# A change to a kernel

A Trainium2 kernel in raw Bass. Each change is traced through the code before it is run; then its result is given, and at the end why.

## The inputs

From the reference program:

~~~python
D_MODEL = 1024
BATCH = 1
SEQ = 512
DEPTH = 2
DEC_BATCH = 8
DEC_SEQ = 1
PAST_LEN = 512
PAGE_SIZE = 128
N_A_LAYERS = DEPTH // 2
N_B_LAYERS = DEPTH - N_A_LAYERS
SSM_EXPAND = 2
SSM_WIDTH = SSM_EXPAND * D_MODEL
SSM_GROUP = 16
SSM_GROUPS = SSM_WIDTH // SSM_GROUP
SSM_STATE = 64
SSM_CHUNK = 128
DT_MIN = 0.001
DT_MAX = 0.1
HEAD_DIM = 64
N_HEADS = D_MODEL // HEAD_DIM
ATTN_WIDTH = N_HEADS * HEAD_DIM
DILATION_GROUPS = ((128, 1), (512, 4), (2048, 16))
N_GROUPS = len(DILATION_GROUPS)
MAX_WINDOW = max(w for w, _ in DILATION_GROUPS)
ALIBI_MAX_EXP = 8.0
RMS_EPS = 1e-6
NEG_INF = -1e30
kernel_name = 'yoco_s5_dilated_alibi_step'
~~~

The reference program's inputs, by name, type and shape:

~~~text
x_prompt: float32 [1, 512, 1024]
x_sample: float32 [8, 1, 1024]
state_s5_re: float32 [1, 8, 128, 64]
state_s5_im: float32 [1, 8, 128, 64]
cache_kv: float32 [8, 512, 2, 16, 64]
a_norm_pre: float32 [1, 1024]
a_w_in: float32 [1, 1024, 4096]
a_lam_re: float32 [1, 128, 64]
a_lam_im: float32 [1, 128, 64]
a_log_dt: float32 [1, 128]
a_b_re: float32 [1, 128, 64, 16]
a_b_im: float32 [1, 128, 64, 16]
a_c_re: float32 [1, 128, 16, 64]
a_c_im: float32 [1, 128, 16, 64]
a_d: float32 [1, 2048]
a_w_glu: float32 [1, 2048, 4096]
a_b_glu: float32 [1, 4096]
a_w_out: float32 [1, 2048, 1024]
a_norm_post: float32 [1, 1024]
kv_norm: float32 [1024]
w_kv: float32 [1024, 2048]
b_norm_pre: float32 [1, 1024]
b_w_in: float32 [1, 1024, 4096]
b_w_out: float32 [1, 1024, 1024]
b_norm_post: float32 [1, 1024]
~~~

## The kernel

This version passes the check below. Parts that the changes do not touch are left out, as marked.

~~~python
import math
from contextlib import ExitStack
import concourse.bass as bass
from concourse import mybir
F32 = mybir.dt.float32
F32R = mybir.dt.float32r
ALU = mybir.AluOpType
ACT = mybir.ActivationFunctionType
AX_X = mybir.AxisListType.X
P = 128
D = 1024
DT = D // P
W2 = 2048
WT = W2 // P
SEQ = 512
NS = 8
TOK = SEQ + NS
CUTS = ((0, 256), (256, TOK))
G = 128
NP = G // 2
CH = 16
ST = 64
# ... lines 23 to 33 stand in the diff
HD = 64
SLOPE = [[2.0 ** (-8.0 * (g * N_HEADS + h + 1) / 48) for h in range(N_HEADS)] for g in range(3)]
class Memory:
    def __init__(self, nc):
# ... lines 38 to 40 left out
    def at(self, name, shape, offset, dtype=F32):
        size = 4
        for n in shape[1:]:
            size *= n
        size = (size + 31) // 32 * 32
        assert self.base + offset + size <= self.end, (name, offset, size, self.end - self.base)
        return self.nc.alloc_sbuf_tensor_at(name, shape, dtype, offset=self.base + offset), offset + size
class Dense:
    def __init__(self, nc, mem, name, units, first):
        def sem(x):
            return nc.alloc_semaphore(f"{name}_{x}")
        self.nc = nc
        self.mem = mem
        self.units = units
        self.first = first
# ... lines 56 to 63 left out
    def split_hi(self, act, n, s, turn):
        act.wait_ge(self.landed[s], 16 * (turn + 1))
        act.wait_ge(self.unit_read, n + 1)
        act.activation(self.mem.wh[s][:, :, :], self.mem.raw[s][:, :, :], ACT.Copy).then_inc(self.hi_ready, 1)
    def split_lo(self, pool, n, s):
        pool.wait_ge(self.hi_ready, n + 1)
        pool.tensor_tensor(self.mem.wl[s][:, :, :], self.mem.raw[s][:, :, :],
                           self.mem.wh[s][:, :, :].bitcast(F32), ALU.subtract).then_inc(self.lo_ready, 1)
# ... lines 72 to 75 left out
    def load_first(self, sp, before=None, total=0):
        for n in range(2):
            if before:
                sp.wait_ge(before.lo_ready, total + n + 1)
            sp.dma_start(self.mem.raw[n][:, :, :], self.first[n]).then_inc(self.landed[n], 16)
# ... lines 81 to 83 left out
    def split_hi_first(self, act, before=None, total=0):
        for n in range(2):
            act.wait_ge(self.landed[n], 16)
            if before:
                act.wait_ge(before.unit_read, total + n + 1)
            act.activation(self.mem.wh[n][:, :, :], self.mem.raw[n][:, :, :], ACT.Copy).then_inc(self.hi_ready, 1)
# ... lines 90 to 98 left out
    def products(self, a, s, xh, xl, k0, first, last, wait_block=None):
        nc, mem = self.nc, self.mem
        for k in range(8):
            if wait_block:
                wait_block(k0 + k)
            terms = ((mem.wh, xh), (mem.wh, xl), (mem.wl, xh))
# ... lines 105 to 111 left out
        nc, mem = self.nc, self.mem
# ... lines 113 to 137 left out
def cols(i, n=P):
    return bass.ds(i * n, n)
# ... lines 140 to 152 left out
def plan(nc):
    mem = Memory(nc)
    o = 0
    mem.ident, o = mem.at("ident", [P, P], o)
    mem.ones, o = mem.at("ones", [P, P], o)
    mem.vec, o = mem.at("vec", [P, NVEC], o)
    mem.cst, o = mem.at("cst", [P, 8], o)
    o = 2048
    mem.xT, o = mem.at("xT", [P, DT, TOK], o)
    mem.acth_at = o
    mem.acth, o = mem.at("act_hi", [P, WT, TOK], o, F32R)
    mem.actl_at = o
    mem.actl, o = mem.at("act_lo", [P, WT, TOK], o, F32R)
    mem.ring_at = o
    mem.raw, mem.wh, mem.wl = [], [], []
    for s in range(2):
        t, o = mem.at(f"raw{s}", [P, 8, P], o)
        mem.raw.append(t)
    for s in range(2):
        t, o = mem.at(f"w_hi{s}", [P, 8, P], o, F32R)
        mem.wh.append(t)
        t, o = mem.at(f"w_lo{s}", [P, 8, P], o, F32R)
        mem.wl.append(t)
    mem.rest = o
    return mem
def setup(nc, mem, ten, dram):
    R = mem.rest
    mem.XH, o = mem.at("XH", [P, 2, NP, YC], R)
    mem.Ct, o = mem.at("Ct", [P, 2, NP, CH], o)
# ... lines 182 to 188 stand in the diff
    mem.p1_at = o
    a = mem.acth_at
    xtok, a = mem.at("xtok", [P, SEQ // P, D], a)
    crow, a = mem.at("crow", [P, 2, 8, P], mem.acth_at + DT * TOK * 4)
    h0row, a = mem.at("h0row", [NP, 2, NS, P], a)
    assert a <= mem.actl_at
    mem.norm_a = nm = Norm(nc, mem, "norm_a", mem.actl_at + DT * TOK * 4)
    xsam, a = mem.at("xsam", [NS, D], nm.end)
    vrow, a = mem.at("vrow", [NVEC, P], mem.p1_at)
    lam, a = mem.at("lam", [NP, 2, P], a)
    ldt, a = mem.at("ldt", [NP, 2], a)
    dtr, a = mem.at("dtr", [NP, 2], a)
# ... lines 201 to 204 left out
    acc, aux = mem.acc, mem.aux
    w_in = blocks(ten["a_w_in"][0, :, :])
    mem.u_proj = dn = Dense(nc, mem, "u_proj", 1, [w_in[:, :, cols(n)] for n in range(2)])
    with ExitStack() as ctx:
        def sem(x):
            return nc.alloc_semaphore(f"setup_{x}")
# ... lines 211 to 247 left out
        def _(pool):
            pool.memset(mem.ident[:, :], 0.0).then_inc(masks, 1)
            pool.memset(mem.ones[:, :], 1.0)
            pool.memset(mem.cst[:, :], EPS)
            pool.memset(mem.XH[:, :, :, 0], 0.0).then_inc(masks, 1)
# ... lines 253 to 257 left out
        def _(pe):
# ... lines 259 to 266 left out
            for f in range(DT):
# ... lines 268 to 271 left out
                nc.tensor.transpose(acc[f % 2][:, SEQ:SEQ + NS], xsam[:, P * f:P * f + P],
                                    mem.ident[0:NS, 0:NS]).then_inc(full, 1)
            pe.wait_ge(v_in, 16 * 7)
            nc.tensor.transpose(aux[3][:, 0:NVEC], vrow[:, :], mem.ident[0:NVEC, 0:NVEC]).then_inc(full, 1)
# ... lines 276 to 295 left out
        def _(act):
# ... lines 297 to 302 left out
            for f in range(DT):
                act.wait_ge(full, f + 1)
                act.activation(mem.xT[:, f, :], acc[f % 2][:, 0:TOK], ACT.Copy).then_inc(x_moved, 1)
# ... lines 306 to 312 left out
        def _(v):
# ... lines 314 to 385 left out
            for r in range(4):
                v.wait_ge(full, 10 + r)
                pairs = slice(NP // 2 * (r % 2), NP // 2 * (r % 2) + NP // 2)
                v.tensor_copy(mem.Ct[:, r // 2, pairs, :], aux[2 + r % 2][:, :].rearrange("p (c o) -> p c o", o=CH)).then_inc(free, 1)
# ... lines 390 to 392 left out
class Norm:
    def __init__(self, nc, mem, name, at):
        def sem(x):
            return nc.alloc_semaphore(f"{name}_{x}")
        self.nc, self.mem, self.name = nc, mem, name
# ... lines 398 to 405 left out
        self.root, at = mem.at(f"{name}_root", [P, TOK], at)
        self.rstd, at = mem.at(f"{name}_rstd", [P, TOK], at)
# ... lines 408 to 416 left out
    def add(self, pe, f, q, first=False, last=False):
# ... lines 418 to 432 left out
    def apply(self, v, gains, first, n0=0):
        mem = self.mem
        def low(f):
            v.wait_ge(self.act_hi, n0 + f + 1)
            v.tensor_tensor(mem.actl[:, first + f, :], self.tmp[f % 2][:, :],
                            mem.acth[:, first + f, :].bitcast(F32), ALU.subtract).then_inc(self.act_lo, 1)
# ... lines 439 to 447 left out
    def apply_tile(self, v, gains, first, f, n0):
        mem = self.mem
# ... lines 450 to 452 left out
        v.tensor_tensor(mem.actl[:, first + f, :], self.tmp[f % 2][:, :],
                        mem.acth[:, first + f, :].bitcast(F32), ALU.subtract).then_inc(self.act_lo, 1)
        v.wait_ge(self.act_lo, n0 + f + 1)
    def apply_tile_hi(self, act, first, f, n0):
        act.wait_ge(self.scaled, n0 + f + 1)
        act.activation(self.mem.acth[:, first + f, :], self.tmp[f % 2][:, :], ACT.Copy).then_inc(self.act_hi, 1)
    def apply_hi(self, act, first, n0=0):
        for f in range(DT):
            act.wait_ge(self.scaled, n0 + f + 1)
            act.activation(self.mem.acth[:, first + f, :], self.tmp[f % 2][:, :], ACT.Copy).then_inc(self.act_hi, 1)
# ... lines 463 to 468 stand in the diff
    for s in range(2):
        t, o = mem.at(f"Ux{s}", [P, BG, UC], o)
        U.append(t)
    ust = []
    for s in range(2):
        t, o = mem.at(f"u_out{s}", [P, TOK], o)
# ... lines 475 to 483 stand in the diff
    for s in range(2):
        t, a = mem.at(f"b_tab{s}", [P, BP, 2, P], a)
        tab.append(t)
    assert a <= mem.ring_at
    aux = mem.aux
    su, w = dram["u"], blocks(ten["a_w_in"][0, :, :])
    su_p = su[:, 0:SEQ].rearrange("(g i) (j c) -> j i g c", i=CH, j=L)
    su_s = su[:, SEQ:TOK].rearrange("(g i) s -> i g s", i=CH)
    with ExitStack() as ctx:
        def sem(x):
            return nc.alloc_semaphore(f"states_{x}")
        dn = mem.u_proj
        mem.z_proj = nxt = Dense(nc, mem, "z_proj", 1, [w[:, :, W2 + P * n:W2 + P * n + P] for n in range(2)])
        zeroed = sem("zeroed")
        u_copied, u_stored = sem("u_copied"), sem("u_stored")
        chunks_stored = [sem("chunks_stored0"), sem("chunks_stored1")]
        U_in = [sem("U_in0"), sem("U_in1")]
# ... lines 501 to 507 stand in the diff
        def _(sp):
            def load(b):
                for i in range(2):
                    dn.load(sp, 2 * b + i, i, w[:, :, cols(2 * b + i)])
# ... lines 512 to 518 stand in the diff
                    sp.dma_start(su[cols(2 * b + i), :], ust[i][:, :]).then_inc(u_stored, 16)
                sp.wait_ge(u_stored, 32 * b + 64)
# ... lines 521 to 529 stand in the diff
            sp.wait_ge(zeroed, 2)
            load(1)
            store_and_gather(0, 0, 0)
            def batch(b, q, h):
# ... lines 534 to 536 left out
            paired(sp, 2, NB, batch)
            nxt.load_first(sp, dn, WT)
            store_chunks(NB - 2, 0, NB // 2 - 1)
            store_and_gather(NB - 1, 1, NB // 2 - 1)
            store_chunks(NB - 1, 1, NB // 2 - 1)
            for s in range(2):
                sp.wait_ge(chunks_stored[s], 16 * (NB // 2) + 16)
        @block.gpsimd
        def _(pool):
            for s in range(2):
                pool.memset(U[s][:, :, :], 0.0).then_inc(zeroed, 1)
# ... lines 548 to 552 left out
        def _(act):
            def copy_u(m, i, b):
                dn.wait_tile(act, m)
                act.wait_ge(u_stored, 32 * b + 32)
                act.activation(ust[i][:, :], columns(mem.acc[i]), ACT.Copy).then_inc(u_copied, 1)
                act.wait_ge(u_copied, m + 1)
                act.sem_inc(dn.acc_free[i], 1)
            def copy_tab(b):
                for r in range(4):
                    act.wait_ge(tr_full, 4 * b + r + 1)
                    act.activation(tabT[:, 2 * r:2 * r + 2, :, :],
                                   aux[r % 2][:, :].rearrange("p (c z m) -> p c z m", c=2, z=2),
                                   ACT.Copy).then_inc(tr_free, 1)
# ... lines 566 to 575 stand in the diff
                    copy_u(2 * b - 2 + i, i, b - 1)
                    dn.split_hi(act, 2 * b + i, i, b)
                if not first:
                    copy_x(b - 2)
                copy_tab(b - 1)
            batch(1, 1, 0, True)
            paired(act, 2, NB, batch)
            for i in range(2):
                copy_u(WT - 2 + i, i, NB - 1)
            nxt.split_hi_first(act, dn, WT)
            copy_x(NB - 2)
            copy_tab(NB - 1)
            copy_x(NB - 1)
        @block.vector
        def _(v):
            v.sem_inc(mul_done, 1)
# ... lines 592 to 598 stand in the diff
                    return mem.cb[:, :, z, cols(b, BP)].rearrange("p j c -> p c j").unsqueeze(3).broadcast_to([P, BP, L, CH])
                def inp(z):
                    return mem.Bt[:, z, cols(b, BP), :].unsqueeze(2).broadcast_to([P, BP, L, CH])
                for z in range(2):
# ... lines 603 to 606 left out
                    v.tensor_tensor(tab[:, :, z, :], t1[:, :, :, :].rearrange("p c j i -> p c (j i)"),
                                    t2[:, :, :, :].rearrange("p c j i -> p c (j i)"),
                                    ALU.subtract if z == 0 else ALU.add).then_inc(mul_done, 1)
                v.wait_ge(mul_done, 6 * b + 7)
                for e in range(2):
                    q = slice(64 * e, 64 * e + 64)
                    v.tensor_copy(cbd[q, :, 0, e, :], mem.Ct[q, 0, cols(b, BP), :])
                    ins = v.tensor_scalar(cbd[q, :, 1, e, :], mem.Ct[q, 1, cols(b, BP), :], -1.0, None, ALU.mult)
                ins.then_inc(tab_ready, 1)
            def copy_k(b):
                v.wait_ge(k_full, b + 1)
                for t in range(2):
                    ins = v.scalar_tensor_tensor(mem.kts[:, bass.ds(2 * b + t, 1), 0:P].rearrange("p o k -> p (o k)"), skip[:, :], mem.vec[:, bass.ds(V_D + 2 * b + t, 1)],
                                                 aux[2][:, P * t:P * t + P], ALU.mult, ALU.add)
                ins.then_inc(k_moved, 1)
            def batch(b, q, h, first=False):
                if not first:
# ... lines 624 to 629 stand in the diff
        @block.tensor
        def _(pe):
            pe.sem_inc(x_full, 8)
            pe.sem_inc(x_free, 2)
            pe.sem_inc(tr_free, 2)
            def tables(b, tab):
                pe.wait_ge(tab_ready, b + 1)
                pe.wait_ge(x_free, 4 * b + 2)
# ... lines 638 to 644 left out
                for r in range(4):
                    pe.wait_ge(tr_free, 4 * b + r + 1)
                    for c in range(2):
                        for z in range(2):
                            ins = nc.tensor.transpose(aux[r % 2][:, 256 * c + P * z:256 * c + P * z + P],
                                                      tab[:, 2 * r + c, z, :], mem.ident[:, :])
                    ins.then_inc(tr_full, 1)
            def inputs(b, s, turn):
                pe.wait_ge(U_in[s], 160 * turn + 160)
                pe.wait_ge(tr_free, 4 * b + 6)
                pe.wait_ge(k_moved, b + 1)
                for r in range(4):
                    pe.wait_ge(x_free, 4 * b + r + 1)
# ... lines 658 to 666 stand in the diff
                for i in range(2):
                    dn.tile(pe, 2 * b + i, i, b, mem.acth, mem.actl)
            def batch(b, q, h):
                u_tiles(b)
# ... lines 671 to 676 left out
            paired(pe, 2, NB, batch)
            inputs(NB - 1, 1, NB // 2 - 1)
def c_table(mem, v, b, t1, t2, out, mul, n):
# ... lines 680 to 683 left out
    for z in range(2):
# ... lines 685 to 689 left out
        if z == 0:
            v.tensor_tensor(out[:, :, 0, :], a, d, ALU.subtract).then_inc(mul, 1)
        else:
            v.scalar_tensor_tensor(out[:, :, 1, :], a, -1.0, d, ALU.mult, ALU.subtract).then_inc(mul, 1)
    v.wait_ge(mul, 6 * n + 7)
def gate_and_scan(nc, mem, ten, dram):
    o = mem.scan_at
    zst = []
# ... lines 698 to 704 stand in the diff
    s1, o = mem.at("state_t1", [P, NS, NP], o)
    s2, o = mem.at("state_t2", [P, NS, NP], o)
# ... lines 707 to 718 stand in the diff
        def sem(x):
            return nc.alloc_semaphore(f"scan_{x}")
# ... lines 721 to 727 stand in the diff
        def _(sp):
            for s in range(2):
                sp.sem_inc(z_stored[s], 16)
            def store(m, i):
                sp.wait_ge(z_copied, m + 1)
                sp.dma_start(dram["z"][cols(m), :], zst[i][:, :]).then_inc(z_stored[i], 16)
# ... lines 734 to 736 left out
            paired(sp, 2, WT, tile)
# ... lines 738 to 747 left out
            for s in range(2):
                sp.wait_ge(z_stored[s], 16 * (WT // 2) + 16)
# ... lines 750 to 753 left out
        def _(act):
            def silu(m, i, h):
                dn.wait_tile(act, m)
                act.wait_ge(z_stored[i], 16 * h + 16)
                act.activation(zst[i][:, :], columns(mem.acc[i]), ACT.Silu).then_inc(z_copied, 1)
# ... lines 759 to 762 left out
                dn.split_hi(act, m, i, h)
            paired(act, 2, WT, tile)
            for i in range(2):
                silu(WT - 2 + i, i, WT // 2 - 1)
# ... lines 767 to 785 stand in the diff
                ins.then_inc(fin, 1)
                v.wait_ge(fin, count[0])
            hr, hi = (mem.XH[:, z, :, C_FIRST:C_LAST].rearrange("p c s -> p s c") for z in range(2))
# ... lines 789 to 801 stand in the diff
            for r in range(5):
                n = min(4, 18 - 4 * r)
                v.wait_ge(s_full, r + 1)
                v.tensor_copy(rows[:, 4 * r:4 * r + n, :],
                              aux[r % 4][0:NP, 0:P * n].rearrange("p (s m) -> p s m", m=P)).then_inc(s_free, 1)
        @block.tensor
        def _(pe):
            dn.start(pe)
            paired(pe, 0, WT, lambda m, a, h: dn.tile(pe, m, a, h, mem.acth, mem.actl))
            pe.wait_ge(ended, 1)
            flat = so[:, :, :, :].rearrange("p z s c -> p (z s) c")
            for r in range(5):
                if r == 4:
                    pe.wait_ge(s_free, 1)
                for q in range(4 * r, min(4 * r + 4, 18)):
                    ins = nc.tensor.transpose(aux[r % 4][0:NP, P * (q % 4):P * (q % 4) + P], flat[:, q, :], mem.ident[:, :])
                ins.then_inc(s_full, 1)
def outputs(nc, mem, ten, dram):
    o = mem.p3_at
# ... lines 821 to 829 stand in the diff
    for s in range(2):
        t, o = mem.at(f"c_tab{s}", [P, BP, 2, P], o)
        C8.append(t)
    C8 = [mem.C_early] + [C8[b % 2] for b in range(1, NB)]
    U = mem.U_early + [U[b % 2] for b in range(2, NB)]
    w_glu = blocks(ten["a_w_glu"][0, :, :])
    mem.glu = nxt = Dense(nc, mem, "glu", 2, [w_glu[:, 8 * n:8 * n + 8, W2:W2 + P] for n in range(2)])
    assert o <= mem.rest
    acc, aux = mem.acc, mem.aux
    with ExitStack() as ctx:
        def sem(x):
            return nc.alloc_semaphore(f"outputs_{x}")
        t_full, t_moved = sem("toeplitz_full"), sem("toeplitz_moved")
        U_in = [sem("U_in0"), sem("U_in1")]
        y_full, y_moved = sem("y_full"), sem("y_moved")
# ... lines 845 to 850 stand in the diff
            for b in range(2, NB):
                if b >= 4:
                    sp.wait_ge(y_full, 4 * b - 4)
                sp.dma_start(U[b][:, :, :], dram["u_chunks"][b, :, :, :]).then_inc(U_in[b % 2], 16)
            sp.wait_ge(mul, 6 * (NB - 1) + 1)
# ... lines 856 to 861 left out
        def _(pe):
            def toeplitz(m):
                if m:
                    pe.wait_ge(t_moved, m)
                for j in range(L):
                    ins = nc.tensor.transpose(acc[0][:, P * j:P * j + P], mem.kts[:, m, CH * (7 - j):CH * (7 - j) + P],
                                              mem.ident[:, :])
                ins.then_inc(t_full, 1)
            def products(m):
                b, s = m // 2, m % 2
                if b >= 2:
                    pe.wait_ge(U_in[b % 2], 16 * (b // 2))
                if b >= 1:
                    pe.wait_ge(tab, b)
                pe.wait_ge(t_moved, m + 1)
                if m >= 2:
                    pe.wait_ge(y_moved, 2 * m - 2)
                for c in range(4):
# ... lines 880 to 886 stand in the diff
                            ins = nc.tensor.matmul(aux[2 * s + e][0:YC, P * c:P * c + P], mem.XH[q, z, 4 * m + c, :],
                                                   C8[b][q, 4 * s + c, z, :], start=False, stop=z == 1, skip_group_check=True)
                            if c == 3 and z == 1:
                                ins.then_inc(y_full, 1)
            def rows(m):
# ... lines 892 to 901 stand in the diff
                    toeplitz(m + 1)
                products(m)
                if m:
                    rows(m - 1)
            rows(WT - 1)
# ... lines 907 to 909 left out
        def _(act):
            def copy_t(m):
# ... lines 912 to 914 left out
                act.activation(T[m // 2 % 2][:, :, P * (m % 2):P * (m % 2) + P],
                               acc[0][:, :].rearrange("p (j k) -> p j k", j=L), ACT.Copy).then_inc(t_moved, 1)
            def copy_y(m):
                if m >= 2:
                    act.wait_ge(r_full, m - 1)
                for h in range(2):
                    act.wait_ge(y_full, 2 * m + h + 1)
                    act.activation(Yt[m % 2][:, :, :].rearrange("n j (c e o) -> n e j c o", e=2, o=CH)[:, h, :, :, :],
                                   aux[2 * (m % 2) + h][0:YC, :].rearrange("n (c j o) -> n j c o", c=4, j=L),
                                   ACT.Copy).then_inc(y_moved, 1)
            def gelu(m):
                act.wait_ge(r_full, m + 1)
                act.wait_ge(lo_r, m + 1)
                act.activation(yt[m % 2][:, :], columns(acc[1]), ACT.Gelu_apprx_tanh).then_inc(gel, 1)
                act.wait_ge(gel, m + 1)
                act.activation(mem.acth[:, m, :], yt[m % 2][:, :], ACT.Copy).then_inc(hi_r, 1)
            copy_t(0)
            for m in range(WT):
                if m + 1 < WT:
# ... lines 934 to 938 left out
            gelu(WT - 1)
        @block.vector
        def _(v):
            v.sem_inc(lo_r, 2)
            v.sem_inc(mul, 1)
            def build(b):
                if b >= 3:
# ... lines 946 to 951 stand in the diff
                                ALU.subtract).then_inc(lo_r, 1)
            build(1)
            for b in range(1, NB):
                low(2 * b - 2)
                if b + 1 < NB:
                    build(b + 1)
                low(2 * b - 1)
            for m in range(WT - 2, WT):
                low(m)
def glu(nc, mem, ten, dram):
    o = mem.rest
    mem.yh, o = mem.at("y_hi", [P, WT, TOK], o, F32R)
    mem.yl, o = mem.at("y_lo", [P, WT, TOK], o, F32R)
    mem.glu_end = o
    sg, zt, yt = [], [], []
# ... lines 967 to 971 left out
    with ExitStack() as ctx:
        def sem(x):
            return nc.alloc_semaphore(f"gate_{x}")
        dn = mem.glu
        w_out = blocks(ten["a_w_out"][0, :, :])
        mem.a_out = nxt = Dense(nc, mem, "a_out", 2, [w_out[:, 8 * n:8 * n + 8, 0:P] for n in range(2)])
# ... lines 978 to 982 left out
        def _(sp):
            def tile(i, s, h, have=0):
# ... lines 985 to 989 left out
                sp.dma_start(zt[s][:, :], dram["z"][cols(i), :]).then_inc(z_in[s], 16)
# ... lines 991 to 1000 left out
        def _(pe):
            paired(pe, 1, 2 * WT, lambda m, a, h: dn.tile(pe, m, a, h, mem.acth, mem.actl))
            nxt.start(pe)
            pe.wait_ge(dn.acc_free[0], WT + 1)
            nxt.early_tile(pe, mem.yh, mem.yl, lambda k: pe.wait_ge(lo_r, k + 3))
        @block.scalar
        def _(act):
            def high(i, s):
                act.wait_ge(prod, i + 3)
                act.activation(mem.yh[:, bass.ds(i, 1), :].rearrange("p o n -> p (o n)"), yt[s][:, :], ACT.Copy).then_inc(hi_r, 1)
            def tile(i, s, h, first=False):
# ... lines 1012 to 1018 left out
                act.activation(sg[s][:, :], columns(mem.acc[0]), ACT.Sigmoid,
                               bias=mem.vec[:, bass.ds(V_BGLU + WT + i, 1)]).then_inc(dn.acc_free[0], 1)
# ... lines 1021 to 1027 left out
        def _(v):
            def tile(i, s, h):
                dn.wait_tile(v, 2 * i + 1)
                v.wait_ge(dn.acc_free[0], i + 2)
                v.scalar_tensor_tensor(sg[s][:, :], columns(mem.acc[1]), mem.vec[:, bass.ds(V_BGLU + i, 1)],
                                       sg[s][:, :], ALU.add, ALU.mult).then_inc(dn.acc_free[1], 1)
# ... lines 1034 to 1037 left out
                v.tensor_tensor(yt[s][:, :], sg[s][:, :], zt[s][:, :], ALU.mult).then_inc(prod, 1)
                v.wait_ge(hi_r, i + 1)
                at = bass.ds(i, 1)
                v.tensor_tensor(mem.yl[:, at, :].rearrange("p o n -> p (o n)"), yt[s][:, :],
                                mem.yh[:, at, :].rearrange("p o n -> p (o n)").bitcast(F32), ALU.subtract).then_inc(lo_r, 1)
            v.sem_inc(lo_r, 2)
            paired(v, 0, WT, tile)
def residual(nc, mem, name, dn, ten_w, units, xh, xl, gains, o_at, norm_at, natural=False, next_norm=None,
             nxt=None):
    ot, _ = mem.at(f"{name}_o", [P, DT, TOK], o_at)
    w = blocks(ten_w)
    with ExitStack() as ctx:
        def sem(x):
            return nc.alloc_semaphore(f"{name}_{x}")
# ... lines 1052 to 1115 left out
        def _(v):
            def tile(m, a, h):
                dn.wait_tile(v, m)
                x = ot[:, bass.ds(m, 1), :].rearrange("p o n -> p (o n)")
                if natural:
                    v.tensor_copy(x[:, 0:SEQ].rearrange("p (j c) -> p j c", j=L),
                                  columns(mem.acc[a])[:, 0:SEQ].rearrange("p (c j) -> p j c", j=L))
                    v.tensor_copy(x[:, SEQ:TOK], columns(mem.acc[a])[:, SEQ:TOK]).then_inc(dn.acc_free[a], 1)
                else:
                    v.tensor_copy(x, columns(mem.acc[a])).then_inc(dn.acc_free[a], 1)
            paired(v, 0, DT, tile)
            nm.invert(v)
            for f in range(DT):
# ... lines 1129 to 1133 left out
                v.tensor_tensor(mem.xT[:, f, :], mem.xT[:, f, :], nm.tmp[f % 2][:, :], ALU.add).then_inc(added, 1)
            v.wait_ge(added, 2 * DT)
def ssm_out(nc, mem, ten, dram):
    mem.kv_norm = Norm(nc, mem, "norm_kv", mem.glu_end + 6 * TOK * 4)
    wk = blocks(ten["w_kv"])
    mem.proj = Dense(nc, mem, "proj", 1, [wk[:, :, cols(n)] for n in range(2)])
# ... lines 1140 to 1152 left out
def mixer(nc, mem, ten, dram):
# ... lines 1154 to 1164 left out
    knat, _ = mem.at("k_block", [P, 4, D], o)
# ... lines 1166 to 1205 left out
    for n, at in enumerate([x + half * i for i in range(4) for x in (mem.rest, k_end, k_end + 4 * half)] +
                           [s_at, s_at + half, q_at, q_at + half]):
# ... lines 1208 to 1218 left out
    ot, _ = mem.at("attn_out", [P, DT, TOK], mem.acth_at)
    kR, _ = mem.at("k_residue", [P, DT, TOK], mem.acth_at)
    zb, _ = mem.at("zb", [P, DT, TOK], mem.actl_at)
    mem.ylo, _ = mem.at("o_lo", [P, DT, TOK], mem.acth_at, F32R)
    mem.yhi, _ = mem.at("o_hi", [P, DT, TOK], mem.actl_at, F32R)
    acc, aux = mem.acc, mem.aux
# ... lines 1225 to 1229 left out
    mem.b_out = nxt = Dense(nc, mem, "b_out", 1, [w_out[:, :, cols(n)] for n in range(2)])
# ... lines 1231 to 1254 left out
    with ExitStack() as ctx:
        def sem(x):
            return nc.alloc_semaphore(f"mix_{x}")
# ... lines 1258 to 1277 left out
        def _(sp):
# ... lines 1279 to 1293 left out
            def store_new_kv():
                sp.wait_ge(smp_moved, 1)
                out = ten["s_kv"][:, SEQ - 1, :, :, :].rearrange("s z h d -> z s (h d)")
                for z in range(2):
                    for f in range(DT):
                        at = NS * (DT * z + f)
                        sp.dma_start(out[z, :, cols(f)], rows[at:at + NS, :]).then_inc(new_kv, 16)
            def decode_rows(m):
# ... lines 1302 to 1306 left out
                for z, at in enumerate((slice(SEQ - P, SEQ), slice(0, SEQ - 3, 4))):
                    sp.dma_start(krow[i][:, :, z, :],
                                 cache[s:s + 4, at, 0, cols(f)].rearrange("s t x -> t s x")).then_inc(d_in[i], 16)
# ... lines 1310 to 1344 left out
            sp.dma_start(vnew[:, :], ten["s_kv"][:, SEQ - 1, 1, :, :].rearrange("s h d -> s (h d)")).then_inc(vn_in, 16)
            for n in range(9, 12):
                v_rows(n)
            for n in range(2):
                sp.wait_ge(dn.lo_ready, TILES + n + 1)
                sp.dma_start(mem.raw[n][:, :, :], nxt.first[n]).then_inc(nxt.landed[n], 16)
# ... lines 1351 to 1353 left out
        def _(pool):
            def finish_unit(n):
# ... lines 1356 to 1358 left out
                pool.tensor_tensor(x[:, 2, :], x[:, 2, :], x[:, 3, :], ALU.add).then_inc(scaled, 1)
# ... lines 1360 to 1372 left out
        def _(pe):
# ... lines 1374 to 1474 left out
            def turn_new_kv():
                pe.wait_ge(kv_ready, 2 * DT)
                nc.tensor.transpose(aux[3][:, 0:P], kvs[:, :, :, :].rearrange("p z f s -> p (z f s)"),
                                    mem.ident[:, :]).then_inc(smp_full, 1)
# ... lines 1479 to 1505 left out
            for t in range(Q0, TILES):
# ... lines 1507 to 1511 left out
                for k in range(8):
                    terms = ((mem.wh, xb[0]), (mem.wh, xb[1]), (mem.wl, xb[0]))
# ... lines 1514 to 1557 left out
        def _(v):
# ... lines 1559 to 1563 left out
            def kv_tile(m):
# ... lines 1565 to 1571 left out
                v.tensor_copy(kvs[:, m // DT, f, :], x[:, SEQ:TOK]).then_inc(dn.acc_free[m % 2], 1)
# ... lines 1573 to 1580 left out
            def bias(n):
# ... lines 1582 to 1587 left out
                x, src, head = S[n % 4], bank[n % 2], 2 * f + h
# ... lines 1589 to 1607 left out
            def gate(f):
                v.wait_ge(z_ready, f + 1)
                v.wait_ge(o_moved, f + 1)
                v.tensor_tensor(ot[:, f, 0:SEQ], ot[:, f, 0:SEQ], zb[:, f, 0:SEQ], ALU.mult).then_inc(gated, 1)
            def low(f):
                v.wait_ge(y_hi, f + 1)
                v.tensor_tensor(mem.ylo[:, f, 0:SEQ], ot[:, f, 0:SEQ], mem.yhi[:, f, 0:SEQ].bitcast(F32),
                                ALU.subtract).then_inc(y_lo, 1)
# ... lines 1616 to 1697 left out
            v.tensor_tensor(y_s[:, :, :], od[:, :, :], zb[:, :, SEQ:TOK], ALU.mult).then_inc(ys_ready, 1)
            v.wait_ge(ys_hi, 1)
            v.tensor_tensor(mem.ylo[:, :, SEQ:TOK], y_s[:, :, :], mem.yhi[:, :, SEQ:TOK].bitcast(F32),
                            ALU.subtract).then_inc(ys_lo, 1)
# ... lines 1702 to 1704 left out
        def _(act):
            def move_rows(m):
                f = m % DT
                if m < DT:
                    act.wait_ge(t_full, m + 1)
                    act.activation(knat[:, :, cols(f)], aux[0][:, :].rearrange("p (b x) -> p b x", b=4),
                                   ACT.Copy).then_inc(t_moved, 1)
                else:
                    for i, dst in enumerate((vnat, vres)):
                        act.wait_ge(t_full, DT + 2 * f + i + 1)
                        act.activation(dst[:, f, :, :], aux[1 + i][:, :].rearrange("p (b x) -> p b x", b=4),
                                       ACT.Copy).then_inc(t_moved, 1)
            def move_new_kv():
                act.wait_ge(smp_full, 1)
                act.activation(rows[:, :], aux[3][:, 0:P], ACT.Copy).then_inc(smp_moved, 1)
            def move_keys(n):
# ... lines 1721 to 1723 left out
                act.activation(keysT[n % 2][:, :], aux[3][:, 0:2 * P], ACT.Copy).then_inc(kt_moved, 1)
            def move_scoresT(f):
                act.wait_ge(sT_full, NS * f + NS)
                act.activation(scT[:, :, :, 2 * f:2 * f + 2],
                               aux[3][:, 2 * P:2 * P + 6 * NS].rearrange("p (s g e) -> p g s e", s=NS, g=3),
                               ACT.Copy).then_inc(sT_moved, 1)
            def move_values(part):
                act.wait_ge(dv_full, 2 * part + 2)
                act.activation(joined[part][:, 512:1024], aux[3 - 2 * part][:, :], ACT.Copy).then_inc(dv_moved, 1)
# ... lines 1733 to 1764 left out
            def move_probs(n):
# ... lines 1766 to 1769 left out
                act.activation(PT[h][:, r, :, :], aux[n % 2][:, 0:3 * P].rearrange("p (c x) -> p c x", c=3),
                               ACT.Copy).then_inc(p_moved, 1)
            def high(f):
                act.wait_ge(gated, f + 1)
                act.activation(mem.yhi[:, f, 0:SEQ], ot[:, f, 0:SEQ], ACT.Copy).then_inc(y_hi, 1)
# ... lines 1775 to 1783 left out
            for t in range(Q0, TILES):
# ... lines 1785 to 1800 left out
                if t < Z0 and (t - Q0) % 3 == 2:
                    s = (t - Q0) // 3
                    act.dma_start(ten["s_kv"][s, 0:SEQ - 1, :, :, :],
                                  ten["cache_kv"][s, 1:SEQ, :, :, :]).then_inc(mem.cache_moved, 16)
# ... lines 1805 to 1816 left out
            for n in range(2):
                act.wait_ge(nxt.landed[n], 16)
                act.wait_ge(dn.unit_read, TILES + n + 1)
                act.activation(mem.wh[n][:, :, :], mem.raw[n][:, :, :], ACT.Copy).then_inc(nxt.hi_ready, 1)
# ... lines 1821 to 1824 left out
            act.activation(mem.yhi[:, :, SEQ:TOK], y_s[:, :, :], ACT.Copy).then_inc(ys_hi, 1)
# ... lines 1826 to 1828 left out
def write_y(nc, mem, ten, dram):
    yo, o = mem.at("y_rows", [P, 4, D], mem.acth_at)
    ys, o = mem.at("y_sample_rows", [NS, D], o)
    acc = mem.acc
    with ExitStack() as ctx:
        def sem(x):
            return nc.alloc_semaphore(f"write_{x}")
# ... lines 1836 to 1838 left out
        def _(pe):
            for n in range(5):
                if n >= 2:
                    pe.wait_ge(moved_a if n % 2 == 0 else moved_v, n // 2)
                for f in range(DT):
                    if n < 4:
                        out, src = acc[n % 2][:, P * f:P * f + P], mem.xT[:, f, P * n:P * n + P]
                    else:
                        out, src = acc[0][0:NS, P * f:P * f + P], mem.xT[:, f, SEQ:TOK]
# ... lines 1848 to 1850 left out
        def _(act):
            for n in (0, 2, 4):
                act.wait_ge(full, n + 1)
                if n < 4:
                    act.activation(yo[:, n, :], acc[0][:, :], ACT.Copy).then_inc(moved_a, 1)
                else:
                    act.activation(ys[:, :], acc[0][0:NS, :], ACT.Copy).then_inc(moved_a, 1)
        @block.vector
        def _(v):
            for n in (1, 3):
                v.wait_ge(full, n + 1)
                v.tensor_copy(yo[:, n, :], acc[1][:, :]).then_inc(moved_v, 1)
# ... lines 1863 to 1879 left out
def trunk(nc, ten, phases=99):
    mem = plan(nc)
# ... lines 1882 to 1886 left out
    with ExitStack() as ctx:
        mem.acc = [ctx.enter_context(nc.psum_tensor(f"acc{a}", [P, 1024], F32)) for a in range(2)]
        mem.aux = [ctx.enter_context(nc.psum_tensor(f"aux{a}", [P, 512], F32)) for a in range(4)]
        mem.cache_moved = nc.alloc_semaphore("cache_moved")
# ... lines 1891 to 1900 left out
    at = 4 * (n % 32)[:, None, None] + np.arange(4)[None, :, None]
# ... lines 1902 to 1929 left out
~~~

## The check

Each version is built for the chip and then run in the instruction-level simulator with its race detector on. The run must end, and the outputs must be finite and agree with the reference within bounds. A version can fail by a data race, a semaphore race, a deadlock, NaN or inf, wrong values, a read of memory that it has not written, or a refusal by the build. The simulator fills memory that was never written with NaN and refuses most reads of bytes that still belong to an earlier tile. The race detector takes semaphore waits and drains, with what follows from them, as order. Queue order serves between TensorE's matmuls and transposes, except in the row-tile case below; on another engine it does not order a compute instruction's write after an earlier compute instruction's read, whatever the distance. It also counts as data races, when nothing orders them, two engines on one PSUM bank and 32-partition quadrant, reads included; two matmuls from different row tiles of one tiling mode into one bank and quadrant; and two Pool instructions in which different Q7 cores both read or both write the same 16 partitions, the cores being counted from each operand's start partition. A wait on an engine's compute instruction covers its earlier compute instructions. Most reads of SBUF or PSUM bytes last written under another tensor's name are refused, padding included.

## Change 1, to the kernel above

~~~diff
--- before.py
+++ after.py
@@ -23,11 +23,11 @@
 L = 8
 NC = SEQ // L
 EPS = 1e-6
-C_FIRST = NC
+C_FIRST = NC + 1
 C_LAST = C_FIRST + NS
-YC = C_FIRST + NS
-UC = C_LAST + NS
-XC = UC - NC + 1
+YC = C_LAST
+UC = NS + YC
+XC = NS + NC
 V_APRE, V_APOST, V_KV, V_BPRE, V_BPOST, V_D, V_BGLU = 0, 8, 16, 24, 32, 40, 56
 NVEC = 88
 N_HEADS = 16
@@ -182,7 +182,7 @@
     mem.apow, o = mem.at("apow", [P, L + 1, 2, NP], o)
     mem.kts, o = mem.at("kernel_rows", [P, WT, 2 * P - CH], o)
     mem.p3_at = o
-    mem.Xs, o = mem.at("Xs", [P, 2, NP, XC], o)
+    mem.Xs, o = mem.at("Xs", [P, 2, NP, NS], o)
     mem.scan_at = o
     mem.Bt, o = mem.at("Bt", [P, 2, NP, CH], o)
     mem.cb, o = mem.at("cb", [P, L, 2, NP], o)
@@ -463,6 +463,17 @@
 NB = 8
 BG = G // NB
 BP = BG // 2
+def couple(mem, v, a8, b, src, dst, terms, total, chain, n):
+    x, y = (mem.XH[:, :, cols(b, BP), i:i + NC - 1:2] for i in (src, dst))
+    for z in range(2):
+        a = a8[:, z, :, cols(b, BP)].unsqueeze(3).broadcast_to([P, 2, BP, NC // 2])
+        ins = v.tensor_tensor(terms[:, z, :, :, :], x, a, ALU.mult)
+    ins.then_inc(chain, 1)
+    v.wait_ge(chain, 3 * n + 1)
+    v.tensor_tensor(total[:, :, :, :], terms[:, :, 0, :, :], terms[:, :, 1, :, :], ALU.add).then_inc(chain, 1)
+    v.wait_ge(chain, 3 * n + 2)
+    v.tensor_tensor(y, y, total[:, :, :, :], ALU.add).then_inc(chain, 1)
+    v.wait_ge(chain, 3 * n + 3)
 def states(nc, mem, ten, dram):
     U = []
     o = mem.p1_at
@@ -475,9 +486,12 @@
         ust.append(t)
     cbd, o = mem.at("c_blockdiag", [P, BP, 2, 2, CH], o)
     skip, o = mem.at("skip_mask", [P, P], o)
+    mem.a8, o = mem.at("a8_matrix", [P, 2, 2, NP], o)
     a = mem.acth_at + DT * TOK * 4
     tabT, a = mem.at("b_tabT", [P, BP, 2, P], a)
     t1, a = mem.at("tab_t1", [P, BP, L, CH], a)
+    terms, _ = mem.at("pair_terms", [P, 2, 2, BP, NC // 2], a - 4 * BP * L * CH)
+    total, _ = mem.at("pair_sum", [P, 2, BP, NC // 2], a)
     t2, a = mem.at("tab_t2", [P, BP, L, CH], a)
     assert a <= mem.actl_at
     tab, a = [], mem.actl_at + DT * TOK * 4
@@ -501,7 +515,7 @@
         tab_ready, mul_done = sem("tab_ready"), sem("mul_done")
         tr_full, tr_free = sem("tr_full"), sem("tr_free")
         k_full, k_moved = sem("k_full"), sem("k_moved")
-        masked = sem("skip_mask")
+        masked, paired_up = sem("skip_mask"), sem("paired_up")
         x_full, x_free = sem("x_full"), sem("x_free")
         block = ctx.enter_context(nc.Block())
         @block.sync
@@ -512,7 +526,7 @@
             def store_chunks(b, s, turn):
                 sp.wait_ge(U_in[s], 160 * turn + 160)
                 at = dram["u_chunks"][bass.ds(b, 1), :, :, :].rearrange("b p g n -> (b p) g n")
-                sp.dma_start(at, U[s][:, :, 0:YC]).then_inc(chunks_stored[s], 16)
+                sp.dma_start(at, U[s][:, :, NS:UC]).then_inc(chunks_stored[s], 16)
             def store_and_gather(b, s, turn):
                 for i in range(2):
                     sp.wait_ge(u_copied, 2 * b + i + 1)
@@ -521,9 +535,9 @@
                 sp.wait_ge(x_full, 4 * b + 4)
                 sp.wait_ge(chunks_stored[s], 16 * turn + 16)
                 for j in range(L):
-                    sp.dma_start(U[s][CH * j:CH * j + CH, :, 0:NC], su_p[j, :, cols(b, BG), :]).then_inc(U_in[s], 16)
-                sp.dma_start(U[s][0:CH, :, C_FIRST:C_LAST], su_s[:, cols(b, BG), :]).then_inc(U_in[s], 16)
-                sp.dma_start(U[s][P - CH:P, :, C_LAST:UC], su_s[:, cols(b, BG), :]).then_inc(U_in[s], 16)
+                    sp.dma_start(U[s][CH * j:CH * j + CH, :, NS:XC], su_p[j, :, cols(b, BG), :]).then_inc(U_in[s], 16)
+                sp.dma_start(U[s][0:CH, :, NS + C_FIRST:UC], su_s[:, cols(b, BG), :]).then_inc(U_in[s], 16)
+                sp.dma_start(U[s][P - CH:P, :, 0:NS], su_s[:, cols(b, BG), :]).then_inc(U_in[s], 16)
             sp.sem_inc(u_stored, 32)
             for s in range(2):
                 sp.sem_inc(chunks_stored[s], 16)
@@ -566,10 +580,10 @@
             def copy_x(b):
                 for r in range(4):
                     act.wait_ge(x_full, 4 * (b + 2) + r + 1)
-                    x = aux[2 + r % 2][:, 0:4 * UC].rearrange("p (c z n) -> p c z n", c=2, z=2)
+                    x = aux[2 + r % 2][:, 0:4 * XC].rearrange("p (c z n) -> p c z n", c=2, z=2)
                     pair = bass.ds(b * BP + 2 * r, 2)
-                    act.activation(mem.XH[:, :, pair, 1:NC].rearrange("p z c n -> p c z n"), x[:, :, :, 0:NC - 1], ACT.Copy)
-                    act.activation(mem.Xs[:, :, pair, :].rearrange("p z c n -> p c z n"), x[:, :, :, NC - 1:UC],
+                    act.activation(mem.XH[:, :, pair, 1:NC + 1].rearrange("p z c n -> p c z n"), x[:, :, :, NS:XC], ACT.Copy)
+                    act.activation(mem.Xs[:, :, pair, :].rearrange("p z c n -> p c z n"), x[:, :, :, 0:NS],
                                    ACT.Copy).then_inc(x_free, 1)
             def batch(b, q, h, first=False):
                 for i in range(2):
@@ -592,7 +606,11 @@
             v.memset(skip[:, 0:P - CH], 0.0)
             v.tensor_reduce(skip[:, P - CH:P], mem.ident[:, :].rearrange("p (g i) -> p i g", i=CH), AX_X,
                             ALU.add).then_inc(masked, 1)
-            v.wait_ge(masked, 1)
+            for z in range(2):
+                v.tensor_copy(mem.a8[:, z, z, :], mem.apow[:, L, 0, :])
+                ins = v.tensor_scalar(mem.a8[:, z, 1 - z, :], mem.apow[:, L, 1, :], 2.0 * z - 1.0, None, ALU.mult)
+            ins.then_inc(masked, 1)
+            v.wait_ge(masked, 2)
             v.wait_ge(zeroed, 3)
             def build(b, tab):
                 def coef(z):
@@ -624,6 +642,9 @@
                     v.wait_ge(tr_full, 4 * b - 4)
                 build(b, tab[q])
                 copy_k(b)
+                if not (first and b == 0):
+                    v.wait_ge(x_free, 4 * b + 2)
+                    couple(mem, v, mem.a8, b - 1, 1, 2, terms, total, paired_up, b - 1)
             for b in range(2):
                 batch(b, b, 0, True)
             paired(v, 2, NB, batch)
@@ -658,9 +679,9 @@
                     for c in range(2 * r, 2 * r + 2):
                         for z in range(2):
                             for e in range(2):
-                                at = UC * (2 * (c % 2) + z)
-                                ins = nc.tensor.matmul(aux[2 + r % 2][64 * e:64 * e + 64, at:at + UC],
-                                                       tabT[:, c, z, 64 * e:64 * e + 64], U[s][:, 2 * c + e, :],
+                                at = XC * (2 * (c % 2) + z)
+                                ins = nc.tensor.matmul(aux[2 + r % 2][64 * e:64 * e + 64, at:at + XC],
+                                                       tabT[:, c, z, 64 * e:64 * e + 64], U[s][:, 2 * c + e, 0:XC],
                                                        start=True, stop=True)
                     ins.then_inc(x_full, 1)
             def u_tiles(b):
@@ -698,7 +719,7 @@
     for s in range(2):
         t, o = mem.at(f"z_out{s}", [P, TOK], o)
         zst.append(t)
-    a8, o = mem.at("a8_matrix", [P, 2, 2, NP], o)
+    a16, o = mem.at("a16_matrix", [P, 2, 2, NP], o)
     m1, o = mem.at("scan_terms", [P, 2, 2, NP], o)
     m2, o = mem.at("scan_sum", [P, 2, NP], o)
     so, o = mem.at("state_out", [P, 2, NS + 1, NP], o)
@@ -707,12 +728,16 @@
     srow, o = mem.at("state_rows", [NP, 2, NS + 1, P], o)
     a = mem.acth_at + DT * TOK * 4
     mem.C_early, a = mem.at("c_tab_early", [P, BP, 2, P], a)
+    mem.terms, _ = mem.at("couple_terms", [P, 2, 2, BP, NC // 2], a)
     t1, a = mem.at("c_early_t1", [P, BP, L, CH], a)
+    mem.total, _ = mem.at("couple_sum", [P, 2, BP, NC // 2], a)
     t2, a = mem.at("c_early_t2", [P, BP, L, CH], a)
+    terms, total = mem.terms, mem.total
     a, mem.U_early = mem.actl_at + DT * TOK * 4, []
     for s in range(2):
         t, a = mem.at(f"Uy_early{s}", [P, BG, YC], a)
         mem.U_early.append(t)
+    a8, a = mem.at("a8_kept", [P, 2, 2, NP], a)
     aux = mem.aux
     w = blocks(ten["a_w_in"][0, :, :])
     with ExitStack() as ctx:
@@ -721,7 +746,7 @@
         dn = mem.z_proj
         z_copied, u_early, mul = sem("z_copied"), sem("u_early"), sem("c_table")
         z_stored = [sem("z_stored0"), sem("z_stored1")]
-        step, fin, ended = sem("step"), sem("final"), sem("states_ready")
+        step, fin, ended, chain, copied = (sem(x) for x in ("step", "final", "states_ready", "coupled", "a8_copied"))
         s_full, s_free, s_out = sem("rows_full"), sem("rows_moved"), sem("rows_stored")
         block = ctx.enter_context(nc.Block())
         @block.sync
@@ -767,19 +792,28 @@
         @block.vector
         def _(v):
             for z in range(2):
-                v.tensor_copy(a8[:, z, z, :], mem.apow[:, L, 0, :])
-                ins = v.tensor_scalar(a8[:, z, 1 - z, :], mem.apow[:, L, 1, :], 2.0 * z - 1.0, None, ALU.mult)
+                v.tensor_tensor(s1[:, z, :], mem.apow[:, L, z, :], mem.apow[:, L, z, :], ALU.mult)
+            ins = v.tensor_tensor(s1[:, 2, :], mem.apow[:, L, 0, :], mem.apow[:, L, 1, :], ALU.mult)
             ins.then_inc(step, 1)
+            couple(mem, v, mem.a8, NB - 1, 1, 2, terms, total, chain, 0)
+            v.tensor_copy(a8[:, :, :, :], mem.a8[:, :, :, :]).then_inc(copied, 1)
+            v.wait_ge(copied, 1)
+            mem.a8 = a8
             v.wait_ge(step, 1)
-            for c in range(NC):
-                was = mem.XH[:, :, :, c].unsqueeze(1).broadcast_to([P, 2, 2, NP])
-                now = mem.XH[:, :, :, c + 1] if c + 1 < NC else mem.Xs[:, :, :, 0]
-                v.tensor_tensor(m1[:, :, :, :], was, a8[:, :, :, :], ALU.mult).then_inc(step, 1)
-                v.wait_ge(step, 3 * c + 2)
+            for z in range(2):
+                v.tensor_tensor(a16[:, z, z, :], s1[:, 0, :], s1[:, 1, :], ALU.subtract)
+                ins = v.tensor_scalar(a16[:, z, 1 - z, :], s1[:, 2, :], 4.0 * z - 2.0, None, ALU.mult)
+            ins.then_inc(step, 1)
+            v.wait_ge(step, 2)
+            for c in range(NC // 2):
+                was = mem.XH[:, :, :, 2 * c].unsqueeze(1).broadcast_to([P, 2, 2, NP])
+                now = mem.XH[:, :, :, 2 * c + 2]
+                v.tensor_tensor(m1[:, :, :, :], was, a16[:, :, :, :], ALU.mult).then_inc(step, 1)
+                v.wait_ge(step, 3 * c + 3)
                 v.tensor_tensor(m2[:, :, :], m1[:, :, 0, :], m1[:, :, 1, :], ALU.add).then_inc(step, 1)
-                v.wait_ge(step, 3 * c + 3)
+                v.wait_ge(step, 3 * c + 4)
                 v.tensor_tensor(now, now, m2[:, :, :], ALU.add).then_inc(step, 1)
-                v.wait_ge(step, 3 * c + 4)
+                v.wait_ge(step, 3 * c + 5)
             count = [0]
             def link(ins):
                 count[0] += 1
@@ -789,13 +823,15 @@
             ar = mem.apow[:, 1, 0, :].unsqueeze(1).broadcast_to([P, NS, NP])
             ai = mem.apow[:, 1, 1, :].unsqueeze(1).broadcast_to([P, NS, NP])
             for z, (x, y, op) in enumerate(((hr, hi, ALU.subtract), (hi, hr, ALU.add))):
-                v.tensor_copy(so[:, z, 0, :], mem.Xs[:, z, :, 0])
+                v.tensor_copy(so[:, z, 0, :], mem.XH[:, z, :, NC])
                 v.tensor_tensor(s1[:, :, :], x, ar, ALU.mult)
                 link(v.tensor_tensor(s2[:, :, :], y, ai, ALU.mult))
                 link(v.tensor_tensor(s1[:, :, :], s1[:, :, :], s2[:, :, :], op))
                 link(v.tensor_tensor(so[:, z, 1:NS + 1, :], s1[:, :, :],
-                                     mem.Xs[:, z, :, NS + 1:XC].rearrange("p c s -> p s c"), ALU.add))
+                                     mem.Xs[:, z, :, :].rearrange("p c s -> p s c"), ALU.add))
             v.sem_inc(ended, 1)
+            for b in range(NB // 2):
+                couple(mem, v, mem.a8, b, 0, 1, terms, total, chain, b + 1)
             v.sem_inc(mul, 1)
             c_table(mem, v, 0, t1, t2, mem.C_early, mul, 0)
             rows = srow[:, :, :, :].rearrange("p z s m -> p (z s) m")
@@ -821,9 +857,11 @@
     T, U, Yt, yt, C8 = [], [], [], [], []
     for s in range(2):
         for name, shape, l in (("toeplitz", [P, L, BG * CH], T), ("Uy", [P, BG, YC], U),
-                               ("y_chunks", [YC, L, P], Yt), ("y_gelu", [P, TOK], yt)):
+                               ("y_chunks", [YC, L, P], Yt)):
             t, o = mem.at(f"{name}{s}", shape, o)
             l.append(t)
+    yt.append(mem.at("y_gelu0", [P, TOK], o)[0])
+    yt.append(mem.at("y_gelu1", [P, TOK], mem.actl_at + (WT - 1) * TOK * 4)[0])
     o = mem.ring_at
     t1, o = mem.at("c_t1", [P, BP, L, CH], o)
     t2, o = mem.at("c_t2", [P, BP, L, CH], o)
@@ -845,6 +883,7 @@
         r_full = sem("rows_full")
         mul, tab = sem("mul_done"), sem("tab_ready")
         gel, hi_r, lo_r = sem("gelu_done"), sem("hi_ready"), sem("lo_ready")
+        chain = sem("coupled")
         block = ctx.enter_context(nc.Block())
         @block.sync
         def _(sp):
@@ -880,7 +919,8 @@
                     for e in range(2):
                         g = 8 * s + 2 * c + e
                         nc.tensor.matmul(aux[2 * s + e][0:YC, P * c:P * c + P], U[b][:, g, :], T[b % 2][:, :, CH * g:CH * g + CH],
-                                         start=True, stop=False, skip_group_check=True)
+                                         start=c == 0, stop=False, skip_group_check=True)
+                for c in range(4):
                     for z in range(2):
                         for e in range(2):
                             q = slice(64 * e, 64 * e + 64)
@@ -892,10 +932,11 @@
                 pe.wait_ge(y_moved, 2 * m + 2)
                 if m:
                     pe.wait_ge(gel, m)
+                nc.tensor.transpose(acc[1][:, 255 + SEQ:256 + TOK], Yt[m % 2][NC:C_LAST, 0, :], mem.ident[NC:C_LAST, NC:C_LAST])
                 for j in range(L):
-                    nc.tensor.transpose(acc[1][:, 256 + NC * j:256 + NC * j + NC], Yt[m % 2][0:NC, j, :], mem.ident[0:NC, 0:NC])
-                nc.tensor.transpose(acc[1][:, 256 + SEQ:256 + TOK], Yt[m % 2][C_FIRST:C_LAST, 0, :],
-                                    mem.ident[C_FIRST:C_LAST, C_FIRST:C_LAST]).then_inc(r_full, 1)
+                    ins = nc.tensor.transpose(acc[1][:, 256 + NC * j:256 + NC * j + NC], Yt[m % 2][0:NC, j, :],
+                                              mem.ident[0:NC, 0:NC])
+                ins.then_inc(r_full, 1)
             toeplitz(0)
             for m in range(WT):
                 if m + 1 < WT:
@@ -946,6 +987,8 @@
                     v.wait_ge(y_full, 4 * b - 4)
                 c_table(mem, v, b, t1, t2, C8[b], mul, b - 1)
                 v.sem_inc(tab, 1)
+                if b <= NB // 2:
+                    couple(mem, v, mem.a8, b + 3, 0, 1, mem.terms, mem.total, chain, b - 1)
             def low(m):
                 v.wait_ge(hi_r, m + 1)
                 v.tensor_tensor(mem.actl[:, m, :], yt[m % 2][:, :], mem.acth[:, m, :].bitcast(F32),
~~~

### Trace

1. The hunks, in order.
 - Constants: C_FIRST 65, C_LAST 73, YC 73, UC 81, XC 72.
 - `mem.Xs` loses its 17-wide last axis for 8.
 - New `couple`; states adds `mem.a8`, `terms`, `total`, semaphore `paired_up`.
 - U columns are reordered in gather, chunk store, `copy_x` and `inputs`; `masked` now reaches 2.
 - Vector batch waits on `x_free` and couples b-1.
 - gate_and_scan: a16, a8 copy, 32-step scan, couples for batches 0..3.
 - outputs: `y_gelu1` moves into act_lo; matmul start flags and loop split; transposes reordered; couples for batches 4..7.

2. U layout. The DMAs write columns 8..71 (prompt chunks), 73..80 (samples, rows 0..15) and 0..7 (samples, rows 112..127). Column 72 keeps the Pool memset zero. There are 8+2 DMAs, 160 per turn, which matches `U_in`. The store takes `NS:UC`, 73 columns = YC: chunks 0..63, a zero column, samples at 65..72. `inputs` reads 0:72, with `at` up to 216+72=288 of 512 fp32, one bank. `copy_x` sends 8:72 (64 values) to XH 1:65 and 0:8 to Xs. The shapes agree.

3. Algebra. With src=1, dst=2 the slices are 1:64:2 (1..63) and 2:65:2 (2..64), 32 each: the even state gains A8 times the odd one. The scan does XH[2c+2] += A16·XH[2c], c=0..31, ending in XH[64]. With src=0, dst=1, 0..62 feed 1..63. The a8 factor is -ai for z=0 and +ai for z=1. a16 is ar²-ai² and ±2·ar·ai through `4.0 * z - 2.0`. `so` takes XH column NC=64, the final state. The values agree with the old recurrence.

4. Can the new Vector wait `x_free >= 4b+2` deadlock? `copy_k(b)` has already waited `k_full >= b+1`, and `tables(b)` on PE waits `x_free` at 4b+2 first. For b=1 that is 6 = 2 seeded + 4 from `copy_x(0)`. The wait is met on arrival. It also orders the act writes of batch b-1 before `couple`. b=0 is skipped, and b=1..7 couple 0..6. The gate phase takes batch 7.

5. Scratch in states. t1 is 1024 fp32 = 4096 bytes, and `terms` (2·2·8·32 = 1024) starts at `a - 4096`, exactly t1. `total` is 2048 bytes at the start of t2. Each is written before it is read under its own name. Is a WAR left open? Build ends with `v.wait_ge(mul_done, 6 * b + 7)`, covering the last t1/t2 reads. `couple` waits 3n+2 after reading terms and 3n+3 after reading total, so the next build is ordered. n runs 0..6. Closed.

6. `mem.a8` in states: `ins.then_inc(masked, 1)` then wait 2, which covers all four writes.
 Does the gate phase overwrite it before its read? Offsets: rest 109824, XH 37376 → 147200, Ct 8192 → 155392, apow 4608 → 160000, kts 15360 → p3_at 175360, Xs 4096 → scan_at 179456, Bt 8192, cb 4096 → p1_at 191744. Ux 2·5184, u_out 4160, cbd 2048 and skip 512 put a8 at 208832..209856. Gate buffers: z_out 4160, a16 1024, m1 1024, m2 512, so 4608, s1+s2 4096, srow 9216 → 204096. No overlap.

7. Space. Old outputs: p3_at 174848 plus 16384+9216+8192+4160 = 212800. New: 175360+16384+9344+8192+2080 = 211360, below the old peak. States ends at 209856, also below. `a8_kept` lies in act_lo at 16640+9344 = 25984..27008 of 33280. Closed.

8. Gate counts. s1 products: step 1, awaited. a16: step 2, awaited before s1 is reused. c=0: 3,4,5; c=15: 48,49,50; c=31: 96,97,98; the waits match. `chain`: n=0 gives 3, then n=1..4 reach 15. `copied` is awaited before `mem.a8 = a8`. Couple reads of a8_kept follow that wait. t1 of `c_table` follows a chain wait.

9. Outputs: are odd columns ready for PE? Build(b), b=1..4, couples batch b+3 after `sem_inc(tab)`. Products of batch 4 wait tab 4, after builds 1..3, thus couples 4,5,6; batch 5 waits tab 5, after couple 7. Batch 7 waits tab 7. Batches 0..3 were done in the gate phase, before this block. Ordered.

10. Can gelu overwrite `mem.terms` in acth? Terms are at 24832..28928, total to 30976: tiles 11..14 of 2080 bytes. gelu(11) waits `lo_r >= 12` (2 seeded, so ten lows, through low(9)). Build(4) stands before low(5). Ordered. `a8_kept` is in actl tile 12, written by low(12), later than the last couple's waits.

11. `y_gelu1` occupies actl tile 15 (31200..33280), clear of U_early and a8_kept. gelu(15) writes yt[1], and low(15) reads it and writes `actl[:, 15, :]` at the same addresses, element on element, at matching index. Both the tile's last read and its act_lo write are that one instruction, and the next reader sees bytes written as act_lo. Earlier odd tiles wait `lo_r >= m+1`, i.e. low(m-2) done.

12. Start flags. c=0 starts each bank aux[2s+e], clearing its bits over partitions 0..95. c=1..3 without start find clear bits in disjoint columns and overwrite. Then all XH products accumulate, with no later start. The Trainium skill's PSUM page gives exactly this idiom, `first_mm` only on the first matmul in the bank × quadrant. e=0 and e=1 use different banks, so their K=64 row tiles do not meet.

13. Transposes. `Yt[64:73]` starts at legal partition 64 and writes columns 767..775. Column 767 holds row 64, finite but meaningless. j=7 then writes 704..767 and restores it. Is this overlap a row-tile race? The 9-row transpose uses a 32-row tile at 64, the 64-row ones a 64-row tile at 0: different tiling modes, so the stated bank rule for one mode does not apply. The tiles are still different, and the overlapping bytes are new, so whether queue order is granted there stays the residual doubt. The last transpose increments `r_full`, and a wait covers earlier ones.

14. Operands. Couple operands have three free dimensions, all SBUF on Vector. Hidden h0 writes and the u_chunks shape are left out; nothing printed contradicts their use of C_FIRST and YC.

15. Forecast: a pass. The riskiest new access is column 767, written twice from two row tiles, closed by PE issue order between different tiling modes. The next is the late coupling, closed by `pe.wait_ge(tab, b)`.

Verdict before the run: it passes the check (chance of passing: 80 in 100).

### Result

The version passed the check. It also gave the right result on a Trainium2 chip.

## Why change 1 passed

A near version read memory that it had not written, or went out of bounds:

~~~text
RuntimeError: Attempt to read data for sbuf tensor a8_matrix_683 (id: 50) accessed memory that's potentially conflicting with
  - y_chunks1_3020 (line 47, 
~~~

From that version to this one (the hunks that bear on the fault; 4 others are left out):

~~~diff
--- before.py
+++ after.py
@@ -738,4 +738,5 @@
         t, a = mem.at(f"Uy_early{s}", [P, BG, YC], a)
         mem.U_early.append(t)
+    a8, a = mem.at("a8_kept", [P, 2, 2, NP], a)
     aux = mem.aux
     w = blocks(ten["a_w_in"][0, :, :])
@@ -795,5 +796,8 @@
             ins = v.tensor_tensor(s1[:, 2, :], mem.apow[:, L, 0, :], mem.apow[:, L, 1, :], ALU.mult)
             ins.then_inc(step, 1)
-            couple(mem, v, NB - 1, 1, 2, terms, total, chain, 0)
+            couple(mem, v, mem.a8, NB - 1, 1, 2, terms, total, chain, 0)
+            v.tensor_copy(a8[:, :, :, :], mem.a8[:, :, :, :]).then_inc(copied, 1)
+            v.wait_ge(copied, 1)
+            mem.a8 = a8
             v.wait_ge(step, 1)
             for z in range(2):
@@ -982,8 +986,8 @@
                 if b >= 3:
                     v.wait_ge(y_full, 4 * b - 4)
-                if b >= NB // 2:
-                    couple(mem, v, b, 0, 1, mem.terms, mem.total, chain, b - NB // 2)
                 c_table(mem, v, b, t1, t2, C8[b], mul, b - 1)
                 v.sem_inc(tab, 1)
+                if b <= NB // 2:
+                    couple(mem, v, mem.a8, b + 3, 0, 1, mem.terms, mem.total, chain, b - 1)
             def low(m):
                 v.wait_ge(hi_r, m + 1)
~~~

The weakest point is the lifetime of the `a8_matrix` bytes once `outputs` calls `couple`. `outputs` places `y_chunks1` at 205184..209280, while `a8_matrix` sits at 208832..209856, so 448 bytes are shared. `copy_y` writes `Yt[1]` there for odd tiles.

The near version still read `mem.a8` as `a8_matrix` in `build(b)` for b = 4..7. Its message names exactly this pair: `a8_matrix_683` conflicting with `y_chunks1_3020`.

This version copies the matrix in the gate phase with `v.tensor_copy(a8[:, :, :, :], mem.a8[:, :, :, :])`, waits on `copied`, and rebinds `mem.a8 = a8`. `a8_kept` occupies bytes 25984..27008 of act_lo, inside tile 12 (24960..27040). The next writer there is `low(12)`.

The couplings also moved to builds 1..4, the last before `low(5)`. That keeps `mem.terms` and `mem.total` (24832..30976 of act_hi) clear of `gelu(11)`, which can start after `low(9)`. With the earlier placement, `build(7)` ran only after `low(10)`, so that would likely have been a second hazard (not run).

The deciding rule comes from the check text and the message: most reads of bytes last written under another tensor's name are refused. The offsets come from the code.

The trace in hindsight. The forecast was right. Steps 8 and 10 decide it: reads of `a8_kept` follow the `copied` wait, and `low(12)` comes after the last couple. Step 6 tested `a8_matrix` against the gate buffers but not against `y_chunks1` in `outputs`, so the reason for the copy was never stated, and step 15 ranks column 767 first. Step 13 left the double write from two row tiles as a doubt and step 15 closed it on issue order, a guess. The pass settles it for the checker; the chip run gave the right result. Step 14 rested on left-out lines for the h0 writes and the u_chunks shape; the pass settles them too.

To carry over. When a change makes a later phase read a table built in an earlier one, compute the table's byte range against every buffer placed by offset up to the last read, and do the same for scratch reused there.
